# A change to a kernel

A Trainium2 kernel in Tile. Each change is traced through the code before it is run; then its result is given, and at the end why.

## The inputs

From the reference program:

~~~python
D_MODEL = 1024
BATCH = 1
SEQ = 256
DEPTH = 1
GRID_W = 64
CTX_LEN = 256
N_MIXERS = 2
N_CONV_LAYERS = (DEPTH + N_MIXERS - 1) // N_MIXERS
N_DELTA_LAYERS = DEPTH // N_MIXERS
CONV_WIDTH = 31
DN_HEADS = 8
DN_HEAD_DIM = D_MODEL // DN_HEADS
DN_SHORT_CONV = 5
DN_CHUNK = 64
N_DIRS = 2
DN_QKV = 3 * D_MODEL
DN_IN = 4 * D_MODEL + 2 * N_DIRS * DN_HEADS
FFN_HIDDEN = 4 * D_MODEL
EPS = 1e-6
DEPTH_2 = 2
BLOCK_Q = 128
MLA_HEADS = 6
MLA_Q_LORA = 384
MLA_KV_LORA = 256
MLA_NOPE = 64
MLA_ROPE = 32
MLA_V = 64
ROPE_THETA = 10000.0
DSA_HEADS = 5
DSA_DIM = 64
IDX_HEADS = 8
IDX_DIM = 64
DSA_TOPK = 256
SB_HEADS = 5
SB_DIM = 64
REL_BUCKETS = 32
REL_MAX_DIST = 128
D_FF = -(-8 * D_MODEL // (3 * 256)) * 256
PLE_DIM = 256
MIX_WIDTH = MLA_HEADS * MLA_V + DSA_HEADS * DSA_DIM + SB_HEADS * SB_DIM
D_IN = sum(IN_SPLITS)
_drawn_inputs = setup_inputs
def setup_inputs(seed=0):
    out = dict(first_inputs(seed))
    for name, value in second_inputs(seed + 1).items():
        if name != "x":
            out[name + "_2"] = value
    return out
def setup_inputs(seed=0):
    import zlib
    import numpy as np
    out = dict(_drawn_inputs(seed))
    spreads = {}
    factors = {'norm1_g': 5.307,
     'norm2_g': 3.363,
     'conv_b_pw1': 5.529,
     'conv_b_dw': 3.539,
     'conv_ln_g': 4.745,
     'conv_ln_b': 5.328,
     'conv_b_pw2': 4.036,
     'mla_q_norm_2': 7.229,
     'mla_kv_norm_2': 3.897,
     'ple_norm_2': 4.545}
    for name, (base, spread) in spreads.items():
        noise = np.random.default_rng([zlib.crc32(name.encode()), seed]).standard_normal(out[name].shape)
        drawn = base * np.exp(spread * noise) if base else spread * noise
        out[name] = __import__('jax').numpy.asarray(drawn.astype(out[name].dtype))
    for name, factor in factors.items():
        out[name] = (out[name] * factor).astype(out[name].dtype)
    return out
~~~

## The kernel

This version passes the check below. Parts that the changes do not touch are left out, as marked.

~~~python
import math
from contextlib import ExitStack
import numpy as np
import concourse.bass as bass
import concourse.tile as tile
from concourse import mybir
from concourse._compat import with_exitstack
F32 = mybir.dt.float32
F32R = mybir.dt.float32r
AF = mybir.ActivationFunctionType
ALU = mybir.AluOpType
P = 128
T = 256
D = 1024
KB = D // P
TAPS = 31
SEG = 64
NSEG = T // SEG
CIRC = SEG + TAPS // 2
NFREQ = (CIRC - 1) // 2
RANK = 1 + 3 * NFREQ
NHID = 4096 // P
NFF = 2816 // P
BIG = NFF * 512
ALL_K = list(range(KB))
PW2_EARLY, PW2_LATE = [0, 1, 2, 3], [4, 5, 6, 7]
WO_EARLY, WO_LATE = [6, 7, 3, 4], [5, 0, 1, 2]
EPS = 1e-6
# ... lines 29 to 37 stand in the diff
        plan.append((("mod",) + key, 2048, False))
    def mats(name, layer, n):
        for i in range(n):
            plan.append(((name, layer, i), 1024, True))
# ... lines 42 to 65 stand in the diff
        mats("w2", half, 16)
    for l in range(LAYERS):
        for i in range(4):
            plan.append((("v", l, i), 2 * VW, True))
        mats("in", l, 18)
        for name, n in (("ukv", 2), ("uq", 3)):
            for i in range(n):
                plan.append(((name, l, i), 768, True))
        for i in range(1 if l == 0 else 0, 2):
            plan.append((("pp", l, i), 1024, True))
        mats("wo", l, 8)
        mats("gu", l, 44)
        mats("dn", l, 22)
        mats("pg", l, 8)
    return plan
def _groups(plan):
    groups, i = [], 0
    while i < len(plan):
        n = 1
        if plan[i][2] and i + 1 < len(plan) and plan[i + 1][2] and plan[i][1] + plan[i + 1][1] <= 2048:
            n = 2
        groups.append(list(range(i, i + n)))
        i += n
    return groups
# ... lines 90 to 95 stand in the diff
_OFF = np.concatenate([[0], np.cumsum([384, 256, 32, 320, 64, 64, 512, 64, 8, 320, 320, 320])])
CQ, CKV, KR, DQ, DK, DV, IQ, IK, IW, SQ, SK, SV = [int(o) for o in _OFF[:-1]]
def _r(start, n):
    return list(range(start, start + n))
def _in_tiles():
# ... lines 101 to 112 left out
def _uq_cols():
    cols = []
    for h in range(6):
        b = 96 * h
        cols += _r(b, 96) + _r(b + 80, 16) + _r(b + 64, 16)
    return cols
# ... lines 119 to 127 left out
def _mixed(w, early, late):
    m = w.shape[1] // P
    b = w.reshape(w.shape[0] // P, P, m, P)
    first = b[early].transpose(1, 0, 2, 3).reshape(P, -1)
    then = b[late].transpose(1, 2, 0, 3).reshape(P, -1)
    return np.concatenate([first, then], axis=1)
def _flat_stream(a):
    parts = {}
    def cut(name, l, arr, width):
# ... lines 137 to 145 stand in the diff
            parts[("mod", "pair", piece, k)] = wm[:, k, piece * D : (piece + 2) * D]
    pw1 = a["conv_w_pw1"][0].reshape(KB, P, 2, 4, 256)
    halves = [pw1[k, :, :, q].reshape(P, 512) for q, k in PW1]
    cut("pw1", 0, np.concatenate(halves, axis=1), 1024)
    cut("pw2", 0, _mixed(a["conv_w_pw2"][0], PW2_EARLY, PW2_LATE), 1024)
    for half in range(2):
        w1 = a["mlp_w1"][0][:, half * 2048 : (half + 1) * 2048]
        if half == 0:
            w1 = np.concatenate([_mixed(w1[:, :D], ALL_K, []), _tiled(w1[:, D:])], axis=1)
        else:
            w1 = _tiled(w1)
        cut("w1", half, w1, 1024)
        cut("w2", half, _tiled(a["mlp_w2"][0][half * 2048 : (half + 1) * 2048]), 1024)
    for l in range(LAYERS):
# ... lines 160 to 164 left out
        both = np.concatenate([_tiled(ukv[:, UK_COLS]), _rows(ukv[:, UV_COLS]).reshape(P, -1)], axis=1)
# ... lines 166 to 168 left out
        gu = np.stack([_tiled(a["w_gate_2"][l]).reshape(P, NFF, 1024), _tiled(a["w_up_2"][l]).reshape(P, NFF, 1024)], axis=2)
        cut("gu", l, gu.reshape(P, -1), 1024)
        cut("dn", l, _tiled(a["w_down_2"][l]), 1024)
# ... lines 172 to 189 left out
def _vectors(a):
    def cols(v):
# ... lines 192 to 195 left out
    got = {
        "c": cols(a["c"]), "b_mod": cols(a["b_mod"]), "norm1_g": cols(a["norm1_g"]),
        "norm2_g": cols(a["norm2_g"]), "final_g": cols(a["final_g"]),
        "ln_g": cols(a["conv_ln_g"]), "ln_b": cols(a["conv_ln_b"]),
        "b_pw2": cols(a["conv_b_pw2"]), "attn_norm": cols(a["attn_norm_2"]), "ffn_norm": cols(a["ffn_norm_2"]),
        "ple_norm": cols(a["ple_norm_2"]), "final_norm": cols(a["final_norm_2"]),
        "q_norm": cols(a["mla_q_norm_2"]), "kv_norm": cols(a["mla_kv_norm_2"]), "rel": rel,
    }
    out = np.concatenate([got[n] for n in VEC], axis=1)
    return np.ascontiguousarray(out, dtype=np.float32)
# ... lines 206 to 208 left out
def _transforms():
    f = np.arange(1, NFREQ + 1)[None, :]
    turn = lambda n: 2 * np.pi * np.mod(n[:, None] * f, CIRC) / CIRC
    n = np.arange(SEG)
    j = TAPS // 2 - np.arange(TAPS)
    re_w, im_w = np.cos(turn(j)), -np.sin(turn(j))
    re_u, im_u = np.cos(turn(n)), -np.sin(turn(n))
    at = np.concatenate([np.ones((TAPS, 1)), re_w + im_w, re_w, im_w], axis=1)
    bt = np.concatenate([np.ones((SEG, 1)), re_u, im_u - re_u, re_u + im_u], axis=1)
    cos, sin = np.cos(turn(n)), np.sin(turn(n))
    ct = np.concatenate([np.ones((SEG, 1)), 2 * (cos - sin), -2 * sin, -2 * cos], axis=1).T / CIRC
    return at, bt, ct
# ... lines 221 to 227 stand in the diff
        pos += n
    return off, pos
CON, NCON = _const_layout()
CON_FIRST = CON["ident"][0]
def _constants():
    i = np.arange(P)
    row, col = i[:, None], i[None, :]
    ident = (row == col).astype(np.float32)
    ones = np.ones((P, P), np.float32)
    ntri = -(row >= col).astype(np.float32)
    strict = (row < col).astype(np.float32)
    sneg = np.where(row < col, 0.0, NEG)
    diag = np.where(col <= row, 0.0, NEG)
    cmask = np.concatenate([diag, np.zeros((P, P)), diag], axis=1)
    half = 16
    inv = np.float32(10000.0) ** (-np.arange(half, dtype=np.float32) / np.float32(half))
# ... lines 244 to 247 left out
    df = np.maximum(d, 1).astype(np.float32)
    large = 16 + (np.log(df / np.float32(16)) / np.float32(math.log(8.0)) * np.float32(16)).astype(np.int32)
    bucket = np.where(d < 16, d, np.minimum(large, 31))
    hot = (row == bucket[None, :]).astype(np.float32)
    at, bt, ct = (np.zeros((P, n)) for n in (RANK, RANK, SEG))
# ... lines 253 to 263 stand in the diff
LOOK = 2
RAWS = 3
class Weights:
    def __init__(self, nc, raw_pool, split_pool, stream, homes):
        self.nc, self.raw_pool, self.split_pool, self.stream = nc, raw_pool, split_pool, stream
# ... lines 269 to 271 left out
        for idx in GROUPS:
            self.goff.append(off)
            off += P * sum(PLAN[i][1] for i in idx)
        self.parts = {}
        self.half = {}
        self.left = {}
# ... lines 278 to 285 stand in the diff
            idx = GROUPS[g]
            w = sum(PLAN[j][1] for j in idx)
            if PLAN[idx[0]][2]:
                if not self.raw_free:
                    return
# ... lines 291 to 293 left out
            else:
                if not self.homes:
                    return
                t = self.home_of[idx[0]] = self.homes.pop(0)
# ... lines 298 to 300 left out
            for j in idx:
                self.parts[j] = t[:, pos : pos + PLAN[j][1]]
                pos += PLAN[j][1]
            self.next_group += 1
    def hi(self, upto):
        while self.next_split <= min(upto, len(PLAN) - 1):
            i = self.next_split
            if PLAN[i][2]:
                raw = self.parts.pop(i)
                hi = self.split_pool.tile([P, 1024], F32R, tag="hi", name=f"hi{i}")
                self.nc.scalar.copy(hi[:, : PLAN[i][1]], raw)
                if _pool_lo(PLAN[i][0]):
                    self._lo(i, raw, hi, self.nc.gpsimd)
                else:
                    self.half[i] = (raw, hi)
            self.next_split += 1
# ... lines 317 to 321 left out
    def _lo(self, i, raw, hi, eng):
        w = PLAN[i][1]
        lo = self.split_pool.tile([P, 1024], F32R, tag="lo", name=f"lo{i}")
        eng.tensor_sub(lo[:, :w], raw, hi[:, :w])
        self.parts[i] = (hi, lo)
# ... lines 327 to 331 left out
    def _look(self, i):
        n = LOOK
        while n and i + 1 < len(PLAN):
            i += 1
            n -= PLAN[i][2]
        return i
    def ahead(self, hi=False):
        if self.paused:
            return
        if hi:
            self.hi(self._look(self.at - 1))
        self.rest(self._look(self.at - 1))
    def get(self, key, hold=False):
        i = self.at
        assert PLAN[i][0] == key, (PLAN[i][0], key)
        if (self.paused or hold) and PLAN[i][2]:
            assert i in self.parts
# ... lines 349 to 356 stand in the diff
@with_exitstack
def tile_conformer_then_mixer(ctx: ExitStack, tc: tile.TileContext, stream, xT, pT, vec, con, rows_in, taps, out):
    nc = tc.nc
    ctx.enter_context(tc.manual_schedule())
    cp = ctx.enter_context(tc.tile_pool(name="cp", bufs=1))
    rawp = ctx.enter_context(tc.tile_pool(name="rawp", bufs=RAWS))
    spp = ctx.enter_context(tc.tile_pool(name="spp", bufs=LOOK + 1))
    xsp = ctx.enter_context(tc.tile_pool(name="xsp", bufs=2))
    tp = ctx.enter_context(tc.tile_pool(name="tp", bufs=2))
    big = ctx.enter_context(tc.tile_pool(name="big", bufs=1))
    dram = ctx.enter_context(tc.tile_pool(name="dram", bufs=1, space=bass.MemoryType.DRAM))
    pp_ = ctx.enter_context(tc.tile_pool(name="pp_", bufs=8, space=bass.MemoryType.PSUM))
    def bank(name):
        return pp_.tile([P, 512], F32, tag="b", name=name)
    vecs = cp.tile([P, NVEC], F32, name="vecs")
# ... lines 372 to 378 stand in the diff
        cp.tile([P, 2048], F32, tag="pp", name="home0"), xsp.tile([P, 2048], F32, tag="cx", name="home1", bufs=1),
    ]
    pair = xsp.tile([P, 2, 2048], F32, tag="xs", name="home2")
    homes += [pair[:, 0, :], pair[:, 1, :]]
    W = Weights(nc, rawp, spp, stream, homes)
    W.pump()
    def V(name, i=0, n=None):
        off, cnt = VEC[name]
        return vecs[:, off + i : off + i + (n if n is not None else cnt - i)]
    def C(name):
        off, cnt = CON[name]
        return cons[:, off : off + cnt]
# ... lines 391 to 396 stand in the diff
            try:
                next(g)
            except StopIteration:
                gens.remove(g)
# ... lines 401 to 404 left out
    def slot():
        step(stages)
        step(bg)
    def drain():
        while bg:
            slot()
    def ln_exp():
        nc.scalar.preload_act_table_set("natural_log_exp_and_others")
# ... lines 413 to 416 left out
    def split(xs, k, src):
        nc.scalar.copy(xs[:, k, :T], src)
        nc.vector.tensor_sub(xs[:, k, T:], src, xs[:, k, :T])
# ... lines 420 to 422 left out
    class Lag:
# ... lines 424 to 428 left out
        def flush(self):
# ... lines 430 to 432 left out
    def square(src):
        s = tp.tile([P, T], F32, tag="sq", name="sq", bufs=2)
        nc.scalar.activation(s, src, AF.Square)
        return s
    def square_add(acc, src, first, scale=1.0):
# ... lines 438 to 443 left out
    def square_of(m, acc, parts, alone=1):
        if m < KB - alone:
            square_add(acc, h[:, m, :], m == 0)
            parts[:] = [acc]
        else:
            parts.append(square(h[:, m, :]))
    def col_sum(*parts):
        ps = bank("cs_ps")
        for i, part in enumerate(parts):
            nc.tensor.matmul(ps[:, :T], ones, part, start=(i == 0), stop=(i == len(parts) - 1))
        return ps[:, :T]
    def tok_sum(*parts):
        ps = bank("ts_ps")
        for t in range(2):
            for i, part in enumerate(parts):
                nc.tensor.matmul(
                    ps[:, t : t + 1], part[:, t * P : (t + 1) * P], ones[:, 0:1],
                    start=(i == 0), stop=(i == len(parts) - 1),
                )
        return ps[:, :2]
    def mm3(ps, hi, lo, xs, k, first, last):
# ... lines 465 to 475 stand in the diff
            hi, lo = W.get((name, l, i0 + i))
# ... lines 477 to 486 stand in the diff
                    state["m"] += 1
                    state["k"] = 0
                if b == 3:
                    slot()
                    for d in due:
                        take(evac(*d))
                elif i == n_chunks - 1 and b in steps:
                    W.ahead()
                    step(stages)
            if i == n_chunks - 1:
                for d in done:
                    take(evac(*d))
                while stages and flush:
                    step(stages)
            else:
                W.ahead()
            slot()
            if after is not None:
                after(i)
    class Mixed:
        def __init__(self, name, l, xs, early, late, evac):
            self.name, self.l, self.xs, self.early, self.late, self.evac = name, l, xs, early, late, evac
# ... lines 509 to 512 left out
        def _mm(self, hi, lo, b, m, k, first, last):
            ps, s, xs = self.out(m), slice(b * P, (b + 1) * P), self.xs
            kw = dict(skip_group_check=True)
            nc.tensor.matmul(ps, hi[:, s], xs[:, k, :T], start=first and m < 4, stop=False, **kw)
            nc.tensor.matmul(ps, lo[:, s], xs[:, k, :T], start=False, stop=False, **kw)
            nc.tensor.matmul(ps, hi[:, s], xs[:, k, T:], start=False, stop=last, **kw)
        def step(self):
            if self.banks is None:
                self.banks = [bank("mx_ps") for _ in range(4)]
            hi, lo = W.get((self.name, self.l, self.i))
            k = self.early[self.i]
            last = self.i == len(self.early) - 1 and not self.late
            for m in range(8):
                self._mm(hi, lo, m, m, k, self.i == 0, last)
                if m == 3 and not W.paused:
                    slot()
            W.ahead()
            self.i += 1
        def finish(self, hold=False):
            nl, b = len(self.late), 0
            for m in range(8):
                for j, k in enumerate(self.late):
                    if b % 8 == 0:
                        hi, lo = W.get((self.name, self.l, self.i), hold=hold and b == 8 * nl - 8)
                        self.i += 1
                    self._mm(hi, lo, b % 8, m, k, False, j == nl - 1)
                    b += 1
                self.evac(m, self.out(m))
# ... lines 541 to 562 stand in the diff
        row = tp.tile([P, 512], F32, tag="modrow", name="modrow", bufs=1)
# ... lines 564 to 595 stand in the diff
        ps = bank("wf_ps")
        nc.tensor.matmul(ps[:RANK], C("at")[:TAPS], rows1[:TAPS, 512 * c : 512 * c + 512], start=True, stop=True)
        nc.vector.tensor_copy(wf[:RANK, 512 * c : 512 * c + 512], ps[:RANK])
# ... lines 599 to 639 stand in the diff
                bg.append(conv(t, c0, 256 * q + 256))
    stats = tp.tile([P, 2, 3, 6], F32, tag="lnstats", name="lnstats", bufs=1)
    def conv(t, c0, c1):
        n = c1 - c0
        xp = [bank("x_ps") for _ in range(2)]
        for s in range(2):
            r = slice(SEG * s, SEG * s + SEG)
            nc.tensor.matmul(xp[s][:RANK, :n], C("bt")[r], u[r, t, c0:c1], start=True, stop=True)
        yield
        for s in range(2):
            nc.vector.tensor_mul(prods[:RANK, 2 * t + s, c0:c1], xp[s][:RANK, :n], wf[:RANK, c0:c1])
        yield
        o = bank("c_ps")
        for s in range(2):
            nc.tensor.matmul(
                o[SEG * s : SEG * s + SEG, :n], C("ct")[: RANK + 1], prods[: RANK + 1, 2 * t + s, c0:c1],
                start=True, stop=True,
# ... lines 657 to 663 stand in the diff
            q, k = PW1[2 * i + j]
            if k == 0 and q not in gated:
                pw1_bias(q)
            s = slice(512 * j, 512 * j + 512)
            for t in range(2):
                xh, xl = (xs[:, k, T * part + P * t : T * part + P * t + P] for part in range(2))
                kw = dict(start=False, skip_group_check=True)
                nc.tensor.matmul(gated[q][t], xh, hi[:, s], stop=False, **kw)
                nc.tensor.matmul(gated[q][t], xh, lo[:, s], stop=False, **kw)
                nc.tensor.matmul(gated[q][t], xl, hi[:, s], stop=(k == KB - 1), **kw)
            if k == KB - 1:
                bg.append(glu(q))
# ... lines 676 to 704 stand in the diff
    rs = tp.tile([P, 384], F32, tag="t384", name="relrow", bufs=5)
    def bias_rows():
        ps = bank("rel_ps")
        nc.tensor.matmul(ps[:5, :384], V("rel")[:32], C("hot")[:32], start=True, stop=True)
        yield
        nc.scalar.copy(rs[:5], ps[:5, :384])
    def bias_tiles():
        nc.gpsimd.dma_start(rows, rs[:5])
        for hh in range(5):
            nc.gpsimd.dma_start(skew[hh, :P], rows[hh : hh + 1].to_broadcast([P, 384]))
        for hh in range(5):
            flat = skew[hh].rearrange("p c -> (p c)")
            for c0, base, n in ((0, 255, 128), (128, 127, 256)):
                src = flat[base : base + P * 383].rearrange("(p c) -> p c", c=383)[:, :n]
                nc.gpsimd.dma_start(biasr[:, hh, c0 : c0 + n], src)
            yield
    mv_ = tp.tile([P, 2, 2], F32, tag="lnmv", name="lnmv", bufs=1)
    rstd = tp.tile([P, 2], F32, tag="rt", name="rstd")
    for t in range(2):
        nc.vector.bn_aggr(mv_[:, t, :], stats[:, t].rearrange("p a b -> p (a b)"))
    rsqrt_(rstd, mv_[:, :, 1], 1.0)
    nc.scalar.preload_act_table_set("silu_and_others")
    for c in range(2):
        for t in range(2):
            part = cb[:, t, 512 * c : 512 * c + 512]
            nc.vector.tensor_scalar(part, part, mv_[:, t, 0:1], rstd[:, t : t + 1], ALU.subtract, ALU.mult)
    G2 = cp.tile([P, KB], F32, name="G2")
    gb = cp.tile([P, KB], F32, name="gb")
    nc.vector.tensor_mul(gb, mods[:, 2, :], V("b_pw2"))
    for b in range(KB):
        nc.gpsimd.tensor_scalar(h[:, b, :], h[:, b, :], gb[:, b : b + 1], None, ALU.add)
    xs = xsp.tile([P, KB, 512], F32R, tag="xs", name="xs_ln")
    accA = tp.tile([P, T], F32, tag="accA", name="accA")
    hg = bigf[:, 2048 : 2048 + KB * T].rearrange("p (k t) -> p k t", k=KB)
    parts = []
    def ev_pw2(m, ps):
        nc.vector.scalar_tensor_tensor(h[:, m, :], ps, mods[:, 2, m : m + 1], h[:, m, :], ALU.mult, ALU.add)
        square_of(m, accA, parts, 2)
        if m < KB - 2 and m % 2:
            nc.scalar.activation(hg[:, m, :], h[:, m, :], AF.Copy, scale=G2[:, m : m + 1])
# ... lines 745 to 773 stand in the diff
    ln_exp()
    pw2.finish()
    rbc = tp.tile([P, T], F32, tag="rbc", name="rbc")
    ps = col_sum(*parts)
    px = xsp.tile([P, 5, 512], F32R, tag="cx", name="px", bufs=1)
    for k in range(2):
        split(px, k, pTs0[:, k, :])
    W.hi(W.at + 2)
    rsqrt_(rbc, ps, 1.0 / D)
    xs = xsp.tile([P, KB, 512], F32R, tag="xs", name="xs_h2")
    pp0 = cp.tile([P, KB, T], F32, tag="pp", name="pp")
    hi, lo = W.get(("pp", 0, 0))
    pp_ps = [bank("pp_ps") for _ in range(2)]
    for m in range(4):
        for k in range(2):
            s = slice((2 * m + k) * P, (2 * m + k + 1) * P)
            mm3(pp_ps[m // 2][:, (m % 2) * T : (m % 2) * T + T], hi[:, s], lo[:, s], px, k, k == 0, k == 1)
    act_of = {}
    squares = {}
    def w1_square(m, ps):
        a = squares[m] = tp.tile([P, T], F32, tag="t256", name="actv", bufs=6)
        nc.scalar.activation(a, ps, AF.Relu)
        nc.vector.tensor_mul(a, a, a)
    def w1_split(m):
# ... lines 798 to 805 stand in the diff
        nc.vector.tensor_sub(act_of["act"][:, m, T:], a, act_of["act"][:, m, :T])
    xh2 = xs
    w1a = Mixed("w1", 0, xh2, ALL_K, [], None)
    first = W.at
    W.rest(first)
    def h2_scale(k):
        nc.vector.tensor_mul(hg[:, k, :], hg[:, k, :], rbc)
    h2_scale(0)
    h2_scale(1)
    W.paused = True
    for k in range(KB + 1):
        if k < KB:
            nc.scalar.activation(xh2[:, k, :T], hg[:, k, :], AF.Identity, bias=mods[:, 3, k : k + 1])
        if 0 < k and k + 1 < KB:
            h2_scale(k + 1)
        if k > 0:
            nc.vector.scalar_tensor_tensor(
                xh2[:, k - 1, T:], hg[:, k - 1, :], mods[:, 3, k - 1 : k], xh2[:, k - 1, :T], ALU.add, ALU.subtract
            )
            if k == KB:
                bigt = big.tile([P, BIG], F32R, tag="big", name="big1")
                act = act_of["act"] = bigt[:, : 16 * 512].rearrange("p (k t) -> p k t", k=16)
            w1a.step()
        if k == 1:
            W.rest(first + 1)
        if k in (2, 4):
            nc.vector.tensor_copy(pp0[:, k - 2 : k, :].rearrange("p k t -> p (k t)"), pp_ps[k // 2 - 1])
        if k > 1:
            slot()
            W.hi(first + k)
            W.rest(first + k)
    W.paused = False
    drain()
    W.ahead(hi=True)
    def early_tiles():
        order = [0, 4, 1, 5, 2, 6, 3, 7]
        for i in range(KB + 1):
            if i < KB:
                w1_square(order[i], w1a.out(order[i]))
            if i > 0:
# ... lines 846 to 869 stand in the diff
        bigf = big.tile([P, BIG], F32, tag="big", name=f"big_a{l}")
        pos = [0]
        def carve(n):
            s = slice(pos[0], pos[0] + n)
            pos[0] += n
            assert pos[0] <= BIG
            return bigf[:, s]
# ... lines 877 to 886 left out
        mix = xsp.tile([P, KB, 512], F32R, tag="xs", name=f"mix{l}")
        rr = tp.tile([P, T], F32, tag="rbc", name="rr")
        rt = tp.tile([P, 2], F32, tag="rt", name="rt")
        r1 = None if accB is None else tp.tile([P, T], F32, tag="r1", name="r1", bufs=1)
        def token_scales():
            if accB is None:
# ... lines 893 to 924 left out
        for i in range(4):
            hi, lo = W.get(("v", l, i))
# ... lines 927 to 954 left out
            t = tp.tile([P, T], F32, tag="t256", name="cfull", bufs=6)
# ... lines 956 to 1051 left out
        def value_out(g, vt, pT_):
# ... lines 1053 to 1056 left out
            pair = sorted([half[g // 2], (g, vt, pT_)], key=lambda one: one[0])
# ... lines 1058 to 1068 left out
        half = {}
# ... lines 1070 to 1102 left out
        def stick_head(g, qh, kh, vt):
# ... lines 1104 to 1114 left out
            nc.vector.tensor_mul(diagonal(sp), diagonal(sp), C("strict")[:, None, :].to_broadcast([P, 2, P]))
            yield
            yield
            kw = dict(start=False, stop=True, skip_group_check=True)
            nc.tensor.matmul(ps[:, 0:256], C("ntri"), sp[:, 0:256], **kw)
            nc.tensor.matmul(ps[:, 128:256], C("nones"), sp[:, 256:384], **kw)
            nc.tensor.matmul(ps[:, 256:384], C("ntri"), sp[:, 256:384], **kw)
            yield
            nc.vector.tensor_add(diagonal(z), diagonal(z), C("sneg")[:, None, :].to_broadcast([P, 2, P]))
# ... lines 1124 to 1170 left out
        hi, lo = W.get(("ukv", l, 0))
# ... lines 1172 to 1180 left out
        hi, lo = W.get(("ukv", l, 1))
# ... lines 1182 to 1197 left out
        for i in range(4):
            done = []
            if i < 3:
                hi, lo = W.get(("uq", l, i))
# ... lines 1202 to 1216 left out
        i0 = 1 if l == 0 else 0
# ... lines 1218 to 1221 left out
        accF = tp.tile([P, T], F32, tag="accA", name="accF")
        xf = xsp.tile([P, KB, 512], F32R, tag="xs", name=f"xf{l}")
        lag, parts = Lag(), []
        def ev_o(m, ps):
# ... lines 1226 to 1228 left out
            def rest():
                nc.vector.scalar_tensor_tensor(xf[:, m, T:], h[:, m, :], g, xf[:, m, :T], ALU.mult, ALU.subtract)
                square_of(m, accF, parts)
            lag.push(rest)
        wo = Mixed("wo", l, mix, WO_EARLY, WO_LATE, ev_o)
        for k in WO_EARLY:
            while k not in mixed:
# ... lines 1236 to 1238 left out
        drain()
        wo.finish(hold=True)
        W.hi(W.at + 1)
        lag.flush()
        W.ahead(hi=True)
        bigt = big.tile([P, BIG], F32R, tag="big", name=f"big_f{l}")
        act = bigt[:, : NFF * 512].rearrange("p (k t) -> p k t", k=NFF)
        rf = tp.tile([P, T], F32, tag="rbc", name="rf")
        def norm_of(dst):
            yield
            ln_exp()
            ps = col_sum(*parts)
            yield
            rsqrt_(dst, ps, 1.0 / D)
        bg.append(norm_of(rf))
# ... lines 1254 to 1277 stand in the diff
        xnext = None if last else xsp.tile([P, KB, 512], F32R, tag="xs", name=f"xn{l}")
        sums = []
        def ev_pg(m, ps):
            t = tp.tile([P, T], F32, tag="t256", name="plg", bufs=6)
            nc.vector.tensor_mul(t, ps, rp)
            yield
            nc.scalar.activation(t, t, AF.Sigmoid)
            if m == KB - 1:
                ln_exp()
# ... lines 1287 to 1290 left out
            g = V("final_norm", m, 1) if last else V("attn_norm", KB * (l + 1) + m, 1)
            if not last:
                nc.scalar.activation(xnext[:, m, :T], h[:, m, :], AF.Copy, scale=g)
            if m < KB - 1 or not last:
                square_of(m, accN, sums, 1 + last)
# ... lines 1296 to 1298 left out
            if last:
# ... lines 1300 to 1307 left out
    state = (xs, [accA], [accB])
    for l in range(LAYERS):
        state = layer(l, *state)
    rn = tp.tile([P, T], F32, tag="rbc", name="rn")
# ... lines 1312 to 1337 left out
~~~

## The check

Each version is built for the chip and then run in the instruction-level simulator with its race detector on. The run must end, and the outputs must be finite and agree with the reference within bounds. A version can fail by a data race, a semaphore race, a deadlock, NaN or inf, wrong values, a read of memory that it has not written, or a refusal by the build. The simulator fills memory that was never written with NaN and refuses most reads of bytes that still belong to an earlier tile. Tile gives a tile its slot at its first write; tiles of one tag take their slots in the order in which the code first writes them, while other ready work may be reordered; a deadlock over slots is found when the kernel is built.

## Change 1, to the kernel above

~~~diff
--- before.py
+++ after.py
@@ -29,9 +29,9 @@
 NEG = -1.0e30
 VW = 392
 LAYERS = 2
-PW1 = [(q, k) for q in range(3) for k in range(4)]
-PW1_EARLY = len(PW1) // 2
-PW1 += [(q, k) for q in range(3) for k in range(4, 8)] + [(3, k) for k in range(8)]
+PW1 = [(q, k) for c in range(4) for q in range(3) for k in (2 * c, 2 * c + 1)] + [(3, k) for k in range(8)]
+PW1_EARLY = 9
+PW1_MODS = {1: 1, 4: 2, 7: 3}
 def _plan():
     plan = []
     def mod(*key):
@@ -42,24 +42,33 @@
     def pw1(*chunks):
         for i in chunks:
             plan.append((("pw1", 0, i), 1024, True))
-    for j in range(4):
-        mod("first", 0, j)
-    pw1(0, 1, 2, 3)
-    for j in range(4):
-        mod("first", 1, j)
+    def first(c):
+        mod("first", c, 0)
+        mod("first", c, 1)
+    def pw2(*chunks):
+        for i in chunks:
+            plan.append((("pw2", 0, i), 1024, True))
+    first(0)
+    pw1(0)
+    first(1)
+    pw1(1, 2, 3)
+    first(2)
     pw1(4, 5)
-    for n in range(5):
-        pw1(PW1_EARLY + 2 * n, PW1_EARLY + 2 * n + 1)
-        mod("pair", 2, n)
-    for k in range(5, 8):
-        mod("pair", 2, k)
-    for n in range(2):
-        for i in (2 * n, 2 * n + 1):
-            plan.append((("pw2", 0, i), 1024, True))
-        for k in range(4 * n, 4 * n + 4):
-            mod("pair", 4, k)
-    for i in range(4, 8):
-        plan.append((("pw2", 0, i), 1024, True))
+    first(3)
+    pw1(6, 7, 8, 9)
+    for n in range(4):
+        mod("pair", 2, 2 * n)
+        mod("pair", 2, 2 * n + 1)
+        if n < 3:
+            pw1(10 + 2 * n, 11 + 2 * n)
+    mod("pair", 4, 0)
+    pw2(0, 1)
+    for k in range(1, 4):
+        mod("pair", 4, k)
+    pw2(2, 3)
+    for k in range(4, 8):
+        mod("pair", 4, k)
+    pw2(4, 5, 6, 7)
     plan.append((("pp", 0, 0), 1024, True))
     for half in range(2):
         mats("w1", half, 16)
@@ -90,6 +99,7 @@
 PLAN = _plan()
 GROUPS = _groups(PLAN)
 GROUP_OF = {i: g for g, idx in enumerate(GROUPS) for i in idx}
+INDEX = {item[0]: i for i, item in enumerate(PLAN)}
 def _pool_lo(key):
     name, i = key[0], key[2]
     return name in ("pw2", "pg") or (name == "in" and i >= 8 and i % 2 == 0) or (name == "wo" and i >= 4)
@@ -137,9 +147,9 @@
         for i in range(arr.shape[1] // width):
             parts[(name, l, i)] = arr[:, i * width : (i + 1) * width]
     wm = _rows(a["w_mod"][0])
-    for c in range(2):
-        for j in range(4):
-            cols = [wm[:, k, p * D + 512 * c : p * D + 512 * c + 512] for k in (2 * j, 2 * j + 1) for p in range(2)]
+    for c in range(4):
+        for j in range(2):
+            cols = [wm[:, k, p * D + 256 * c : p * D + 256 * c + 256] for k in range(4 * j, 4 * j + 4) for p in range(2)]
             parts[("mod", "first", c, j)] = np.concatenate(cols, axis=1)
     for piece in (2, 4):
         for k in range(KB):
@@ -221,7 +231,7 @@
 def _const_layout():
     off, pos = {}, 0
     for name, n in (
-        ("ones", 128), ("at", RANK), ("bt", RANK), ("ct", SEG), ("sel2", 2), ("sel4", 4), ("ident", 128), ("ntri", 128), ("nones", 128), ("strict", 128), ("sneg", 128),
+        ("ones", 128), ("at", RANK), ("bt", RANK), ("ct", SEG), ("sel1", 1), ("sel4", 4), ("ident", 128), ("ntri", 128), ("nones", 128), ("strict", 128), ("sneg", 128),
         ("cmask", 384), ("cs", 256), ("hot", 384),
     ):
         off[name] = (pos, n)
@@ -253,11 +263,11 @@
     at[:TAPS], one_bt, ct[:RANK] = _transforms()
     bt[:SEG] = bt[SEG:] = one_bt
     ct[RANK] = 1.0
-    sel2, sel4 = np.zeros((P, 2)), np.zeros((P, 4))
+    sel1, sel4 = np.zeros((P, 1)), np.zeros((P, 4))
     for g in range(4):
-        sel2[32 * g, g % 2] = sel4[32 * g, g] = 1.0
+        sel1[32 * g, 0] = sel4[32 * g, g] = 1.0
     got = {
-        "at": at, "bt": bt, "ct": ct, "sel2": sel2, "sel4": sel4, "ident": ident, "ones": ones, "ntri": ntri, "nones": -ones, "strict": strict, "sneg": sneg,
+        "at": at, "bt": bt, "ct": ct, "sel1": sel1, "sel4": sel4, "ident": ident, "ones": ones, "ntri": ntri, "nones": -ones, "strict": strict, "sneg": sneg,
         "cmask": cmask, "cs": cs, "hot": hot,
     }
     return np.ascontiguousarray(np.concatenate([got[n] for n in CON], axis=1), dtype=np.float32)
@@ -278,8 +288,8 @@
         self.home_of = {}
         self.raw_free = RAWS
         self.next_split = self.next_group = 0
-        self.at = 0
         self.paused = False
+        self.at = self._next(0)
     def pump(self):
         while self.next_group < len(GROUPS):
             g = self.next_group
@@ -349,8 +359,16 @@
         elif PLAN[i][2]:
             self.hi(self._look(i))
             self.rest(i)
-        self.at += 1
+        self.at = self._next(i + 1)
         return self.parts.pop(i)
+    def _next(self, i):
+        while i < len(PLAN) and not PLAN[i][2]:
+            i += 1
+        return i
+    def whole(self, key):
+        i = INDEX[key]
+        assert not PLAN[i][2]
+        return i, self.parts.pop(i)
     def used(self, i):
         self.homes.append(self.home_of.pop(i))
         self.pump()
@@ -372,7 +390,17 @@
     cons = cp.tile([P, NCON], F32, name="cons")
     h = cp.tile([P, KB, T], F32, name="h")
     nc.sync.dma_start(vecs, vec)
+    bigf = big.tile([P, BIG], F32, tag="big", name="big0")
+    xn = bigf[:, 0 : KB * T].rearrange("p (k t) -> p k t", k=KB)
+    cb = bigf[:, 0 : 2 * D].rearrange("p (t c) -> p t c", t=2)
+    u = bigf[:, 2048 : 2048 + 2 * D].rearrange("p (t c) -> p t c", t=2)
+    prods = bigf[:, 4096 : 4096 + NSEG * D].rearrange("p (s c) -> p s c", s=NSEG)
+    wf = bigf[:, 8192 : 8192 + D]
+    rows1 = bigf[:, 9216 : 9216 + 2 * D]
+    nc.scalar.dma_start(rows1[:TAPS, :D], taps)
+    nc.scalar.dma_start(rows1[32:33, :], rows_in[:, : 2 * D])
     nc.scalar.dma_start(cons[:, :CON_FIRST], con[:, :CON_FIRST])
+    nc.scalar.dma_start(prods[RANK : RANK + 1], rows_in[:, None, 2 * D :].to_broadcast([1, NSEG, D]))
     nc.sync.dma_start(h, xT)
     xs = xsp.tile([P, KB, 512], F32R, tag="xs", name="xs_h1")
     homes = [
@@ -391,6 +419,10 @@
     ident, ones = C("ident"), C("ones")
     epst = cp.tile([P, 1], F32, name="epst")
     nc.vector.memset(epst, EPS)
+    cz = cp.tile([P, KB, 32], F32, name="cz")
+    nc.vector.memset(cz, 0.0)
+    nc.scalar.preload_act_table_set("silu_and_others")
+    nc.scalar.activation(cz[:, :, 0], V("c"), AF.Silu)
     bg, stages = [], []
     def step(gens):
         for g in list(gens):
@@ -465,11 +497,14 @@
         nc.tensor.matmul(ps, hi, xs[:, k, :T], start=first, stop=False)
         nc.tensor.matmul(ps, lo, xs[:, k, :T], start=False, stop=False)
         nc.tensor.matmul(ps, hi, xs[:, k, T:], start=False, stop=last)
+    def mm_wide(ps, hi, lo, xs, k, first, last):
+        nc.tensor.matmul(ps, hi, xs[:, k, :], start=first, stop=False, skip_group_check=True)
+        nc.tensor.matmul(ps[:, :T], lo, xs[:, k, :T], start=False, stop=last, skip_group_check=True)
     def take(work):
         if work is not None:
             stages.append(work)
             next(work)
-    def gemm(name, l, n_chunks, xs, nk, evac, m0=0, i0=0, after=None, flush=True, steps=(5,)):
+    def gemm(name, l, n_chunks, xs, nk, evac, m0=0, i0=0, after=None, flush=True, steps=(5,), wide=False):
         state = {"m": m0, "k": 0, "ps": None}
         due, done = [], []
         for i in range(n_chunks):
@@ -477,10 +512,10 @@
             due, done = done, []
             for b in range(1024 // P):
                 if state["k"] == 0:
-                    state["ps"] = bank("g_ps")[:, :T]
+                    state["ps"] = bank("g_ps")[:, : 2 * T if wide else T]
                 k = state["k"]
                 s = slice(b * P, (b + 1) * P)
-                mm3(state["ps"], hi[:, s], lo[:, s], xs, k, k == 0, k == nk - 1)
+                (mm_wide if wide else mm3)(state["ps"], hi[:, s], lo[:, s], xs, k, k == 0, k == nk - 1)
                 state["k"] += 1
                 if state["k"] == nk:
                     done.append((state["m"], state["ps"]))
@@ -541,22 +576,18 @@
                 if m < KB - 2:
                     W.ahead()
                 slot()
-    cz = cp.tile([P, KB, 32], F32, name="cz")
-    nc.vector.memset(cz, 0.0)
-    nc.scalar.activation(cz[:, :, 0], V("c"), AF.Silu)
     mods = cp.tile([P, 6, KB], F32, name="mods")
     mod_cols = bank("mod_cols")
     mod_ps = {}
     def mod_chunk(what, which, j):
         if j == 0:
             mod_ps[0] = bank("mod_ps")
-        i = W.at
-        w = W.get(("mod", what, which, j))
+        i, w = W.whole(("mod", what, which, j))
         for g in range(4):
-            k = 2 * j + g // 2 if what == "first" else j
+            k = 4 * j + g if what == "first" else j
             nc.tensor.matmul(
                 mod_ps[0][32 * g : 32 * g + 32, :], cz[:, k, :], w[:, 512 * g : 512 * g + 512],
-                start=(j == 0), stop=(j == (3 if what == "first" else KB - 1)),
+                start=(j == 0), stop=(j == (1 if what == "first" else KB - 1)),
             )
         W.used(i)
     def mod_columns(what, which):
@@ -564,32 +595,36 @@
         nc.scalar.copy(row, mod_ps[0])
         yield
         yield
-        p = which if what == "pair" else 0
-        c = slice(0, 2) if what == "pair" else slice(which, which + 1)
-        at = lambda a: a.rearrange("p (q c b) -> p q c b", q=6, c=2)[:, p : p + 2, c, :]
-        cols = at(mod_cols[:, :48])
-        for b in range(4):
-            nc.tensor.matmul(
-                cols[:, :, :, b], row[:, b * P : (b + 1) * P], C("sel4" if what == "pair" else "sel2"), start=True, stop=True
-            )
+        if what == "pair":
+            at = lambda a: a.rearrange("p (q c b) -> p q c b", q=6, c=2)[:, which : which + 2]
+            cols = at(mod_cols[:, :48])
+            for b in range(4):
+                nc.tensor.matmul(cols[:, :, :, b], row[:, b * P : (b + 1) * P], C("sel4"), start=True, stop=True)
+        else:
+            at = lambda a: a.rearrange("p (q k) -> p q k", q=6)[:, :2, 2 * which : 2 * which + 2]
+            cols = at(mod_cols[:, :48])
+            for b in range(4):
+                nc.tensor.matmul(
+                    cols[:, b // 2, b % 2 : b % 2 + 1], row[:, b * P : (b + 1) * P], C("sel1"), start=True, stop=True
+                )
         yield
         nc.vector.tensor_add(at(mods.rearrange("p q k -> p (q k)")), cols, at(V("b_mod")))
-    bigf = big.tile([P, BIG], F32, tag="big", name="big0")
-    xn = bigf[:, 0 : KB * T].rearrange("p (k t) -> p k t", k=KB)
-    cb = bigf[:, 0 : 2 * D].rearrange("p (t c) -> p t c", t=2)
-    u = bigf[:, 2048 : 2048 + 2 * D].rearrange("p (t c) -> p t c", t=2)
-    prods = bigf[:, 4096 : 4096 + NSEG * D].rearrange("p (s c) -> p s c", s=NSEG)
-    wf = bigf[:, 8192 : 8192 + D]
-    rows1 = bigf[:, 9216 : 9216 + 2 * D]
-    nc.scalar.dma_start(rows1[:TAPS, :D], taps)
-    nc.scalar.dma_start(rows1[32:33, :], rows_in[:, : 2 * D])
-    nc.scalar.dma_start(prods[RANK : RANK + 1], rows_in[:, None, 2 * D :].to_broadcast([1, NSEG, D]))
     ln_exp()
+    b_hi, b_lo = (xs[p : p + 1, 4:7, :].rearrange("p k t -> p (k t)") for p in (32, 64))
+    ones_r = xs[:, 7, :P]
+    b_in = rows1[32:33, : 3 * 512]
+    nc.vector.tensor_copy(ones_r, ones)
+    nc.vector.tensor_copy(b_hi, b_in)
+    nc.vector.tensor_sub(b_lo, b_in, b_hi)
     accA = tp.tile([P, T], F32, tag="accA", name="accA")
     nc.scalar.activation(accA, h[:, 0, :], AF.Square)
+    parts = []
     for k in range(1, KB):
-        s = square(h[:, k, :])
-        nc.vector.tensor_add(accA, accA, s)
+        if k < KB - 1:
+            s = square(h[:, k, :])
+            nc.vector.tensor_add(accA, accA, s)
+        else:
+            parts = [square(h[:, k, :]), accA]
     rbc = tp.tile([P, T], F32, tag="rbc", name="rbc")
     G1 = cp.tile([P, KB], F32, name="G1")
     for c in range(2):
@@ -599,41 +634,53 @@
     gated = {}
     def pw1_bias(q):
         gated[q] = [bank("g_ps") for _ in range(2)]
+        kw = dict(skip_group_check=True)
+        s = slice(512 * q, 512 * q + 512)
         for ps in gated[q]:
-            nc.tensor.matmul(
-                ps, ones[32:33, :], rows1[32:33, 512 * q : 512 * q + 512], start=True, stop=False, skip_group_check=True
-            )
-    mod_chunk("first", 0, 0)
-    ps = col_sum(accA)
+            if q < 3:
+                nc.tensor.matmul(ps, ones_r[32:33, :], b_hi[:, s], start=True, stop=False, **kw)
+                nc.tensor.matmul(ps, ones_r[64:65, :], b_lo[:, s], start=False, stop=False, **kw)
+            else:
+                nc.tensor.matmul(ps, ones[32:33, :], rows1[32:33, s], start=True, stop=False, **kw)
+    for q in range(2):
+        pw1_bias(q)
+    ps = col_sum(*parts)
     rsqrt_(rbc, ps, 1.0 / D)
     nc.scalar.preload_act_table_set("sigmoid_and_others")
-    for k in range(KB):
-        nc.vector.tensor_mul(xn[:, k, :], h[:, k, :], rbc)
-    for j in range(1, 4):
-        mod_chunk("first", 0, j)
     sh = mods[:, 0, :]
-    first = mod_columns("first", 0)
-    next(first)
-    for q in range(3):
-        pw1_bias(q)
-    W.hi(W.at + 1)
+    def quarter(c):
+        mod_chunk("first", c, 0)
+        mod_chunk("first", c, 1)
+        work = mod_columns("first", c)
+        next(work)
+        return work
+    def normed(k0, k1):
+        for k in range(k0, k1):
+            nc.vector.tensor_mul(xn[:, k, :], h[:, k, :], rbc)
+    work = quarter(0)
+    pw1_bias(2)
+    W.hi(W.at)
+    normed(0, 2)
     W.rest(W.at)
-    for _ in first:
+    for _ in work:
         pass
     def modulated(c):
-        s = slice(4 * c, 4 * c + 4)
-        nc.vector.scalar_tensor_tensor(G1[:, s], mods[:, 1, s], 1.0, V("norm1_g", 4 * c, 4), ALU.add, ALU.mult)
-        for k in range(4 * c, 4 * c + 4):
+        s = slice(2 * c, 2 * c + 2)
+        nc.vector.scalar_tensor_tensor(G1[:, s], mods[:, 1, s], 1.0, V("norm1_g", 2 * c, 2), ALU.add, ALU.mult)
+        for k in range(2 * c, 2 * c + 2):
             nc.scalar.activation(xs[:, k, :T], xn[:, k, :], AF.Identity, bias=sh[:, k : k + 1], scale=G1[:, k : k + 1])
             nc.vector.tensor_scalar(xn[:, k, :], xn[:, k, :], G1[:, k : k + 1], sh[:, k : k + 1], ALU.mult, ALU.add)
             nc.vector.tensor_sub(xs[:, k, T:], xn[:, k, :], xs[:, k, :T])
     modulated(0)
+    normed(2, KB)
     def glu(q):
         for t in range(2):
             sg = tp.tile([P, T], F32, tag="t256", name="sg", bufs=6)
             nc.scalar.activation(sg, gated[q][t][:, 256:], AF.Sigmoid)
             nc.vector.tensor_mul(u[:, t, 256 * q : 256 * q + 256], gated[q][t][:, :256], sg)
             yield
+        if q == 3:
+            ln_exp()
         if q > 0:
             c0 = 0 if q == 1 else 256 * q
             for t in range(2):
@@ -657,7 +704,7 @@
             )
         yield
         nc.scalar.copy(cb[:, t, c0:c1], o[:, :n])
-        nc.vector.bn_stats(stats[:, t, max(c0 // 256 - 1, 0), :], cb[:, t, c0:c1])
+        nc.vector.bn_stats(stats[:, t, max(c0 // 256 - 1, 0), :], o[:, :n])
     def pw1_chunk(i):
         hi, lo = W.get(("pw1", 0, i))
         for j in range(2):
@@ -676,29 +723,27 @@
             if j == 1:
                 W.ahead()
             slot()
-    for i in range(4):
+    for i in range(PW1_EARLY):
+        c = PW1_MODS.get(i)
+        if c is not None:
+            work = quarter(c)
         pw1_chunk(i)
-    for j in range(4):
-        mod_chunk("first", 1, j)
-    second = mod_columns("first", 1)
-    next(second)
-    pw1_chunk(4)
-    for _ in second:
-        pass
-    modulated(1)
-    pw1_chunk(5)
+        if c is not None:
+            for _ in work:
+                pass
+            modulated(c)
     nc.scalar.dma_start(cons[:, CON_FIRST:], con[:, CON_FIRST:])
     pTs0 = embedding(0)
-    for n in range(5):
-        for i in (PW1_EARLY + 2 * n, PW1_EARLY + 2 * n + 1):
-            pw1_chunk(i)
-        mod_chunk("pair", 2, n)
-    ln_exp()
-    for k in range(5, 8):
+    for i in range(PW1_EARLY, 16):
+        pw1_chunk(i)
+        mod_chunk("pair", 2, i - PW1_EARLY)
+    mod_chunk("pair", 2, 7)
+    bg.append(mod_columns("pair", 2))
+    later = list(range(KB))
+    while bg:
         slot()
-        mod_chunk("pair", 2, k)
-    bg.append(mod_columns("pair", 2))
-    drain()
+        if later[0] < 4:
+            mod_chunk("pair", 4, later.pop(0))
     biasr = cp.tile([P, 5, 384], F32, name="biasr")
     rows = dram.tile([5, 384], F32, name="rows")
     skew = dram.tile([5, P + 1, 384], F32, name="skew")
@@ -745,29 +790,29 @@
         else:
             nc.vector.tensor_scalar_mul(hg[:, m, :], h[:, m, :], G2[:, m : m + 1])
     pw2 = Mixed("pw2", 0, xs, PW2_EARLY, PW2_LATE, ev_pw2)
-    normed = {}
+    acts = {}
     def ln_act(k):
         ps = bank("tr_ps")
         for t in range(2):
             nc.tensor.transpose(ps[:, P * t : P * t + P], cb[:, t, P * k : P * k + P], ident)
-        n = normed[k] = tp.tile([P, T], F32, tag="t256", name="lnx", bufs=6)
+        n = acts[k] = tp.tile([P, T], F32, tag="t256", name="lnx", bufs=6)
         nc.scalar.activation(n, ps[:, :T], AF.Silu, scale=V("ln_g", k, 1), bias=V("ln_b", k, 1))
     for k in range(KB + 2):
         if k < KB:
             ln_act(k)
         if 0 < k <= KB:
-            split(xs, k - 1, normed[k - 1])
+            split(xs, k - 1, acts[k - 1])
         if k > 1:
             slot()
         j = k - 2
         if j in PW2_EARLY:
             pw2.step()
-            if j % 2:
-                for n in range(4):
-                    mod_chunk("pair", 4, 2 * j - 2 + n)
-                if j == 3:
-                    bg.append(mod_columns("pair", 4))
+            if later:
+                mod_chunk("pair", 4, later.pop(0))
         if j == 4:
+            while later:
+                mod_chunk("pair", 4, later.pop(0))
+            bg.append(mod_columns("pair", 4))
             bg.append(bias_rows())
     drain()
     nc.vector.scalar_tensor_tensor(G2, mods[:, 4, :], 1.0, V("norm2_g"), ALU.add, ALU.mult)
@@ -798,8 +843,10 @@
         split(act_of["act"], m, squares[m])
     def ev_w1(m, ps):
         a = tp.tile([P, T], F32, tag="t256", name="actv", bufs=6)
-        nc.scalar.activation(a, ps, AF.Relu)
-        nc.vector.tensor_mul(a, a, a)
+        nc.scalar.copy(a, ps[:, T:])
+        yield
+        nc.vector.tensor_add(a, ps[:, :T], a)
+        nc.vector.scalar_tensor_tensor(a, a, 0.0, a, ALU.max, ALU.mult)
         yield
         nc.scalar.copy(act_of["act"][:, m, :T], a)
         yield
@@ -846,24 +893,25 @@
                 w1_split(order[i - 1])
             yield
     bg.append(early_tiles())
-    gemm("w1", 0, 8, xh2, KB, ev_w1, m0=8, i0=8, after=lambda i: bg.append(bias_tiles()) if i == 2 else None)
-    def ev_w2a(m, ps):
-        nc.vector.scalar_tensor_tensor(h[:, m, :], ps, mods[:, 5, m : m + 1], h[:, m, :], ALU.mult, ALU.add)
-    gemm("w2", 0, 16, act, 16, ev_w2a)
+    gemm("w1", 0, 8, xh2, KB, ev_w1, m0=8, i0=8, wide=True, after=lambda i: bg.append(bias_tiles()) if i == 2 else None)
+    def add_gated(m, ps):
+        for half in (ps[:, :T], ps[:, T:]):
+            nc.vector.scalar_tensor_tensor(h[:, m, :], half, mods[:, 5, m : m + 1], h[:, m, :], ALU.mult, ALU.add)
+    gemm("w2", 0, 16, act, 16, add_gated, wide=True)
     bigt = big.tile([P, BIG], F32R, tag="big", name="big2")
     act = act_of["act"] = bigt[:, : 16 * 512].rearrange("p (k t) -> p k t", k=16)
-    gemm("w1", 1, 16, xh2, KB, ev_w1)
+    gemm("w1", 1, 16, xh2, KB, ev_w1, wide=True)
     accA = tp.tile([P, T], F32, tag="accA", name="accA")
     accB = tp.tile([P, T], F32, tag="accB", name="accB")
     fa = cp.tile([P, KB], F32, name="fa")
     nc.vector.tensor_mul(fa, V("final_g"), V("attn_norm", 0, KB))
     xs = xsp.tile([P, KB, 512], F32R, tag="xs", name="xs_l0")
     def ev_w2(m, ps):
-        nc.vector.scalar_tensor_tensor(h[:, m, :], ps, mods[:, 5, m : m + 1], h[:, m, :], ALU.mult, ALU.add)
+        add_gated(m, ps)
         split_scaled(xs, m, h[:, m, :], fa[:, m : m + 1])
         square_add(accA, h[:, m, :], m == 0)
         square_add(accB, h[:, m, :], m == 0, scale=V("final_g", m, 1))
-    gemm("w2", 1, 16, act, 16, ev_w2)
+    gemm("w2", 1, 16, act, 16, ev_w2, wide=True)
     def layer(l, xs, accA, accB):
         last = l == LAYERS - 1
         pTs = pTs0 if l == 0 else embedding(l)
@@ -1254,24 +1302,30 @@
         sgf = {}
         def ev_gu(m, ps):
             k = m // 2
+            t = tp.tile([P, T], F32, tag="t256", name="gate" if m % 2 == 0 else "upv", bufs=6)
+            nc.scalar.copy(t, ps[:, T:])
+            yield
+            nc.vector.tensor_add(t, ps[:, :T], t)
+            nc.vector.tensor_mul(t, t, rf)
+            yield
             if m % 2 == 0:
-                sg = tp.tile([P, T], F32, tag="t256", name="sgf", bufs=6)
-                nc.vector.tensor_mul(sg, ps, rf)
-                nc.scalar.activation(sg, sg, AF.Silu)
-                sgf[k] = sg
-            else:
-                t = tp.tile([P, T], F32, tag="t256", name="upv", bufs=6)
-                nc.vector.tensor_mul(t, ps, rf)
-                nc.vector.tensor_mul(t, t, sgf[k])
-                split(act, k, t)
-        gemm("gu", l, 44, xf, KB, ev_gu)
+                nc.scalar.activation(t, t, AF.Silu)
+                sgf[k] = t
+                return
+            nc.vector.tensor_mul(t, t, sgf[k])
+            yield
+            nc.scalar.copy(act[:, k, :T], t)
+            yield
+            nc.vector.tensor_sub(act[:, k, T:], t, act[:, k, :T])
+        gemm("gu", l, 44, xf, KB, ev_gu, wide=True)
         accP = tp.tile([P, T], F32, tag="accA", name="accP")
         xg = xsp.tile([P, KB, 512], F32R, tag="xs", name=f"xg{l}")
         def ev_dn(m, ps):
-            nc.vector.tensor_add(h[:, m, :], ps, h[:, m, :])
+            nc.vector.tensor_add(h[:, m, :], ps[:, :T], h[:, m, :])
+            nc.vector.tensor_add(h[:, m, :], ps[:, T:], h[:, m, :])
             split_scaled(xg, m, h[:, m, :], V("ple_norm", KB * l + m, 1))
             square_of(m, accP, parts)
-        gemm("dn", l, 22, act, NFF, ev_dn)
+        gemm("dn", l, 22, act, NFF, ev_dn, wide=True)
         rp = tp.tile([P, T], F32, tag="rbc", name="rp")
         bg.append(norm_of(rp))
         accN = tp.tile([P, T], F32, tag="accB", name="accN")
~~~

### Trace

1. Hunks in order.
- `PW1`: new order (c, q, k pairs); `PW1_EARLY = 9`, `PW1_MODS`.
- `_plan`: eight "first" chunks, new interleaving of pw1, pair and pw2 entries.
- `INDEX`: key to plan position.
- `_flat_stream`: "first" chunks hold 4 k × 2 pieces × 256 columns.
- Constants: `sel2` becomes `sel1`; later offsets shift by one.
- `Weights`: `at` skips unsplit entries; `whole` pops `self.parts` by key.
- Head: `bigf` views and three scalar DMAs move up; `cz` and Silu move up.
- `mm_wide`, `gemm(wide=)`: 512-column PSUM outputs, tag "b".
- `mod_chunk`, `mod_columns`: new k, stop, `sel1` matmuls into `mod_cols`.
- `b_hi`, `b_lo`, `ones_r` inside `xs`; `pw1_bias` uses them; `quarter`, `normed`, `modulated` in quarters.
- `glu` preload; `bn_stats` reads `o`.
- pw1 loop, pair loops, `later`.
- `ev_w1`, `add_gated`, `ev_w2`, `ev_gu`, `ev_dn` sum two halves.

2. Plan count. `PW1` has 4·3·2 + 8 = 32 entries, two per chunk, so 16 chunks. `_flat_stream` cuts 32 × 512 columns by 1024 and yields chunks 0..15. The new plan lists `pw1(0)`, `(1, 2, 3)`, `(4, 5)`, `(6, 7, 8, 9)`, then for n = 0, 1, 2 `pw1(10 + 2 * n, 11 + 2 * n)`: 10..15. All 16 are present, in order.

3. Does every `W.get` match `PLAN[i][0]`? With `_next`, `at` visits split entries only: pw1 0..15, pw2 0..7, pp. The code asks for pw1 0..8, then `range(PW1_EARLY, 16)` = 9..15, then pw2 through `Mixed`. The assert holds.

4. Pair 2 count. `mod_chunk("pair", 2, i - PW1_EARLY)` for i = 9..15 gives j = 0..6, and `mod_chunk("pair", 2, 7)` closes with `stop` at `KB - 1`. Eight chunks, against eight in the plan.

5. Is each key in `self.parts` when `whole` pops it? `pump` walks groups in order and returns when no home or raw is free; four homes, three raws. At start: first(0) takes two homes, pw1 0 one raw, first(1) two homes, groups (1,2) and (3) two raws; first(2) blocks. `quarter(0)` calls `W.used` twice, so first(2) loads; (4,5) needs a raw. The lines that return a raw are left out. Chunk 0 is consumed before `quarter(1)`, whose parts are already loaded. By `quarter(3)` at i = 7, chunks up to 6 were fetched; group (6,7) lies after first(3) in the plan, so first(3) is loaded. Pair 2, j = 0 follows chunk 9 with all four homes back: j = 0, 1 load, and (10,11) needs one raw. Before j = 2, chunk 11 is split; before j = 6, chunk 15 is split and homes of 0..5 are back. Pair 2, 6 and 7 then load, followed by pair 4, 0.

6. The `while bg` loop calls pair 4 at most for `later[0] < 4`, so `later` never empties there. Pair 4, 1..3 sit behind group pw2 (0,1), which needs one raw; pw1 is fully split by then. Pair 4, 4..7 sit behind pw2 (2,3), a second raw, and are asked for after `pw2.step()` calls or at j == 4. The order is consistent.

7. Does `mod_chunk("pair", 4, 0)` replace `mod_ps[0]` too early? `slot()` runs first in the loop body, and the first step of `mod_columns("pair", 2)` issues `nc.scalar.copy(row, mod_ps[0])`. The rebinding comes after it. `modrow` has `bufs=1`; the pair 2 generator finishes inside `while bg`, before the pair 4 one begins at j == 4.

8. `mod_chunk` "first": group g holds k = 4j + g, 512 columns as p·256 + column. Each g writes its own quadrant, so `start=(j == 0)` clears only that quadrant's bits, as the Trainium skill, "PSUM — Partial Sum Buffer", states for the zero region. `sel1` adds rows 0, 32, 64, 96, summing all eight k. Block b of `row` is piece b // 2, column block 2c + b % 2, which matches `cols[:, b // 2, b % 2]`. Single-shot matmuls with `start=True` leave other data of `mod_cols` intact.

9. Modulation against use. Chunks 0..2 use k = 0, 1; 3..5 use k = 2, 3; 6..8 use 4, 5; 9..11 use 6, 7. `modulated(1)` follows chunk 1, `(2)` chunk 4, `(3)` chunk 7: each precedes its first user. `normed(2, KB)` precedes `modulated(1)`. `xn` aliases `cb`, whose first write comes from `conv` after chunk 10, well after `modulated(3)`.

10. Bias staging. `b_hi` is partition 32, `b_lo` partition 64, of `xs[:, 4:7]`, 1536 elements; `ones_r` is `xs[:, 7, :P]`. `tensor_sub(b_lo, b_in, b_hi)` has both inputs on partition 32, so the same-quadrant rule for two SBUF inputs holds; only the output moves to 64. `pw1_bias(0..2)` all come before `modulated(2)` and `(3)` overwrite those columns of the same tile. The VectorE writes are into an F32R tile, rounding as `split` does.

11. The two bias matmuls. In `pw1_bias`, for q < 3:
`matmul(ps, ones_r[32:33, :], b_hi[:, s], start=True, ...)` then `matmul(ps, ones_r[64:65, :], b_lo[:, s], start=False, ...)`.
K = 1 at partition 32 and K = 1 at partition 64. The Trainium skill, "TensorE: Matmul & The Clock Gate", states that the row tile comes from the operands' start partition and that matmuls in distinct row groups run concurrently. These are row tiles 32 and 64. Both write all 128 partitions and 512 columns of the same bank `ps`, back to back. The Trainium skill, "PSUM — Partial Sum Buffer", states that different row tiles must not access one bank at once, that software must synchronise them, and that such writes raise the collision error. Is anything between them? No line adds a wait; Tile orders two TensorE instructions by queue only. `ones_r`, `b_hi` are complete before `b_lo`; the first pair may be spaced by a wait on `b_lo`, but the second `ps` of q = 0, and q = 1, 2, have no fresh input to wait on. The old code wrote each bias from one row tile and followed with full-array matmuls. The conflict stands.

12. Banks: `mod_cols`, six `gated`, and one rotating slot for `cs_ps` or `mod_ps` make 8. `wf_ps` is released before. `col_sum` follows `pw1_bias(0..1)` with five held. `pw1_bias(3)` at chunk 12 follows `glu(0)`, `glu(1)` release. Tight, with no cycle visible in the printed lines.

13. `mm_wide`: the first matmul covers 512 columns, with `start` at k == 0; `lo` accumulates into the first 256 where bits are set. Sum of halves gives hi·xh + lo·xh + hi·xl. `max(a, 0) * a` equals relu squared. Each evacuation takes one PSUM input per VectorE instruction. `bn_stats` on `o` and the ScalarE copy share a bank across two engines, which Tile serialises. `sgf[k]` is set at the third step of the even generator, which starts ahead of the odd one.

14. Weighing. Counts, keys and values close. The open fault is step 11: unordered writes from row tiles 32 and 64 into one PSUM bank, met at the first `pw1_bias` calls, before the bank pressure of step 12 can matter at run time. A slot deadlock at build is possible but not shown. The forecast is a PSUM bank conflict reported as a data race.

Verdict before the run: it fails with a data race (chance of passing: 30 in 100).

### Result

The version failed with a data race.

~~~text
PsumBankConflict: PSUM bank conflict (core 0): PE WRITE(g_ps_146) and the earlier PE WRITE(g_ps_146) both use PSUM bank 6, partitions 0-31, and nothing orders them: the earlier instruction is PE instruction #3 and engine PE is only synchronized with PE instructions through #0. PSUM collision: two Tensor Engine matmuls from different row tiles (stationary operands at SBUF partitions 32 and 64, tiling mode 32x128) write the same PSUM bank quadrant (partitions 0-127 and 0-127) without ordering. The PE array runs different row tiles of one tiling mode concurrently; on trn2 this is NRT error 1004 (PSUM_COLLISION) at 4 or more fp32 columns per matmul and silently wrong sums at 1-2 columns.
Prior Instruction I-148 :  PE Matmult wait:S[DVE_49]>=4 out=[dt.float32@g_ps_146_set:[[512, 128], [1, 512]]] in=[dt.float32r@xs_h1_90_set+133120:[[4096, 1], [1, 512]], dt.float32r@xs_h1_90_set+134656:[[4096, 1], [1, 128]]] start_tensor_calc=True stop_tensor_calc=False tile_size=(32, 128) tile_position=(32, 0) 
Current Instruction I-149 :  PE Matmult wait:S[DVE_49]>=5 out=[dt.float32@g_ps_146_set:[[512, 128], [1, 512]]] in=[dt.float32r@xs_h1_90_set+264192:[[4096, 1], [1, 512]], dt.float32r@xs_h1_90_set+265728:[[4096, 1], [1, 128]]] start_tensor_calc=False stop_tensor_calc=False tile_size=(32, 128) tile_position=(64, 0) 
~~~

## Trying a fix

Step 11 found this fault. I-148 is the `b_hi` matmul at tile_position (32, 0), I-149 the `b_lo` one at (64, 0). Both write all of `g_ps_146`, bank 6. Its only waits are `DVE_49` counts 4 and 5, neither of which waits for the earlier matmul.

~~~diff
--- before.py
+++ after.py
@@ -611,5 +611,5 @@
         nc.vector.tensor_add(at(mods.rearrange("p q k -> p (q k)")), cols, at(V("b_mod")))
     ln_exp()
-    b_hi, b_lo = (xs[p : p + 1, 4:7, :].rearrange("p k t -> p (k t)") for p in (32, 64))
+    b_hi, b_lo = (xs[32:33, k : k + 3, :].rearrange("p k t -> p (k t)") for k in (4, 1))
     ones_r = xs[:, 7, :P]
     b_in = rows1[32:33, : 3 * 512]
@@ -640,5 +640,5 @@
             if q < 3:
                 nc.tensor.matmul(ps, ones_r[32:33, :], b_hi[:, s], start=True, stop=False, **kw)
-                nc.tensor.matmul(ps, ones_r[64:65, :], b_lo[:, s], start=False, stop=False, **kw)
+                nc.tensor.matmul(ps, ones_r[32:33, :], b_lo[:, s], start=False, stop=False, **kw)
             else:
                 nc.tensor.matmul(ps, ones[32:33, :], rows1[32:33, s], start=True, stop=False, **kw)
~~~

Both halves of the bias now come from row tile 32, so queue order is enough between them. `b_lo` takes columns 1:4 of `xs` and `b_hi` 4:7, which are disjoint, 1536 elements each. `pw1_bias(0)` to `(2)` precede `modulated(0)`, the first to overwrite column 1, so no value is lost. The remaining risk is a second fault that this one hid, in the wide sums or the new plan. Passing is more likely than not. Chance of passing: 77 in 100.

The patched version passed the check.

Both bias matmuls now come from row tile 32, and the run bears out that the values survive the move of `b_lo` to blocks 1 to 3 of `xs`; the patched version was not run on a chip. It cures the fault and keeps the whole change. In exchange, `modulated(0)` and `modulated(1)` overwrite blocks that the bias matmuls read, so those writes must come after them. In the printed lines, only `pw1_bias` had unordered matmuls from different row tiles of one tiling mode that wrote one bank.

## Why change 1 failed

The deciding rule is in the PSUM page cited at step 11: different row tiles cannot access one bank at the same time, and software must synchronise them. Before the change each bias was one matmul, `ones[32:33, :]` against a slice of `rows1[32:33, ...]`, so no second 32-row tile wrote the bank.

A chip would be harmed where the writes overlap (not run): the same page reports the collision error from 4 fp32 columns per matmul upward, and these write 512.

The trace in hindsight. Step 11 decided it. Its allowance that "the first pair may be spaced by a wait on `b_lo`" is settled: the reported pair is likely that first one, and its VectorE wait does not order it.

Step 9 holds on recount: q = 0 queues no `conv`, and q = 1 reaches k = 7 at `PW1` entry 21 (counted from 0), in chunk 10, so the first write of `cb` comes after that. Step 12 is false in "with five held": a tile gets its slot at its first write, and `mod_cols` is first written in `mod_columns("first", 0)`, after `col_sum`, so it holds no bank at that point and the four `gated` banks remain.

Steps 5 and 6 rested on the left-out lines that return raws. The bank pressure of step 12 gave no build deadlock: the failing version was built and ran up to the conflict, and the patched version passed.

To carry over. When a change adds a matmul with K below 128 that writes a PSUM bank, accumulating or not, compare the start partitions of its operands with those of the neighbouring matmuls into that bank. Writes from different row tiles of one tiling mode into the same bank and quadrant need a wait or an explicit drain between them, and queue order does not supply it. Giving both matmuls the same row tile, as here, removes the need.
